# A change to a kernel

A Trainium2 kernel in Tile for eight cores. Each change is traced through the code before it is run; then its result is given, and at the end why.

## The inputs

From the reference program:

~~~python
D_MODEL = 1024
BATCH = 1
SEQ = 512
DEPTH = 1
CHUNK = 64
N_META = 16
LEAD_PAD = CHUNK - N_META
A_HEADS = 16
A_KV_HEADS = 4
A_GROUP = A_HEADS // A_KV_HEADS
A_HEAD_DIM = 64
WINDOW = 128
WINDOW_CHUNKS = WINDOW // CHUNK
G_HEADS = 8
G_DK = 128
G_DV = 128
CONV_K = 4
FFN_HIDDEN = -(-8 * D_MODEL // (3 * 256)) * 256
ALPHA = (2 * DEPTH) ** 0.25
BETA_INIT = (8 * DEPTH) ** -0.25
A_Q = A_HEADS * A_HEAD_DIM
A_KV = A_KV_HEADS * A_HEAD_DIM
G_QK = G_HEADS * G_DK
G_VW = G_HEADS * G_DV
SPLITS = (A_Q, A_KV, A_KV, G_QK, G_QK, G_VW, G_VW, G_HEADS, G_HEADS, D_MODEL, D_MODEL)
SPLIT_IDX = [int(i) for i in np.cumsum(SPLITS)[:-1]]
PROJ_WIDTH = int(sum(SPLITS))
CONV_CH = 2 * G_QK + G_VW
kernel_name = "hybrid_swa_sink_gdn_gated_merge_deepnorm"
_drawn_inputs = setup_float32
def setup_float32(seed: int = 0) -> dict:
    key = jax.random.key(0)
    ks = jax.random.split(key, 24)
    f32 = jnp.float32
    def nrm(k, shape, scale):
        return jax.random.normal(k, shape, f32) * scale
    dt = jnp.exp(jax.random.uniform(ks[9], (DEPTH, G_HEADS), f32, math.log(1e-3), math.log(1e-1)))
    return {
        'x': nrm(ks[0], (BATCH, SEQ, D_MODEL), 1.0),
        'meta': nrm(ks[1], (N_META, D_MODEL), 1.0),
        'ln_in_g': 1.0 + nrm(ks[2], (D_MODEL,), 0.02),
        'ln_in_b': nrm(ks[3], (D_MODEL,), 0.02),
        'w_in': nrm(ks[4], (DEPTH, D_MODEL, PROJ_WIDTH), D_MODEL ** -0.5),
        'b_in': nrm(ks[5], (DEPTH, PROJ_WIDTH), 0.02),
        'attn_sinks': nrm(ks[6], (DEPTH, A_HEADS), 1.0),
        'conv_w': nrm(ks[7], (DEPTH, CONV_K, CONV_CH), CONV_K ** -0.5),
        'a_log': jnp.log(jax.random.uniform(ks[8], (DEPTH, G_HEADS), f32, 1.0, 16.0)),
        'dt_bias': dt + jnp.log(-jnp.expm1(-dt)),
        'gdn_norm_g': 1.0 + nrm(ks[10], (DEPTH, G_DV), 0.02),
        'w_branch_a': nrm(ks[11], (DEPTH, A_Q, D_MODEL), BETA_INIT * A_Q ** -0.5),
        'w_branch_b': nrm(ks[12], (DEPTH, G_VW, D_MODEL), BETA_INIT * G_VW ** -0.5),
        'w_out': nrm(ks[13], (DEPTH, D_MODEL, D_MODEL), BETA_INIT * D_MODEL ** -0.5),
        'b_out': nrm(ks[14], (DEPTH, D_MODEL), 0.02),
        'ln1_g': 1.0 + nrm(ks[15], (DEPTH, D_MODEL), 0.02),
        'ln1_b': nrm(ks[16], (DEPTH, D_MODEL), 0.02),
        'w_ffn_in': nrm(ks[17], (DEPTH, D_MODEL, 2 * FFN_HIDDEN), D_MODEL ** -0.5),
        'w_ffn_out': nrm(ks[18], (DEPTH, FFN_HIDDEN, D_MODEL), BETA_INIT * FFN_HIDDEN ** -0.5),
        'ln2_g': 1.0 + nrm(ks[19], (DEPTH, D_MODEL), 0.02),
        'ln2_b': nrm(ks[20], (DEPTH, D_MODEL), 0.02),
    }
def setup_float32(seed=0):
    import zlib
    import numpy as np
    out = dict(_drawn_inputs(seed))
    spreads = {}
    factors = {'meta': 4.492,
     'ln_in_b': 2.799,
     'b_in': 8.0,
     'attn_sinks': 200.0,
     'gdn_norm_g': 27.684,
     'b_out': 3.285,
     'ln1_g': 2.746,
     'ln1_b': 2.758,
     'ln2_g': 22.744,
     'ln2_b': 23.696,
     'w_branch_a': 5.884}
    for name, (base, spread) in spreads.items():
        noise = np.random.default_rng([zlib.crc32(name.encode()), seed]).standard_normal(out[name].shape)
        drawn = base * np.exp(spread * noise) if base else spread * noise
        out[name] = __import__('jax').numpy.asarray(drawn.astype(out[name].dtype))
    for name, factor in factors.items():
        out[name] = (out[name] * factor).astype(out[name].dtype)
    return out
def setup_inputs():
    return {k: jnp.asarray(v).astype(jnp.bfloat16) for k, v in setup_float32(0).items()}
~~~

## The kernel

This version passes the check below. Parts that the changes do not touch are left out, as marked.

~~~python
from concourse import mybir
import concourse.bass as bass
BF = mybir.dt.bfloat16
F32 = mybir.dt.float32
AF = mybir.ActivationFunctionType
ALU = mybir.AluOpType
AX = mybir.AxisListType
GROUPS = [list(range(8))]
ALL = ("core_a", "core_b", "hbm")
ALPHA = 2.0 ** 0.25
NEG = -1.0e30
TAGS = {"w_k": ("w2k", 7), "w_v": ("w2k", 7), "w_q": ("w2k", 7), "w_aq": ("w2k", 7), "w_ga": ("w2k", 7), "w_gb": ("w2k", 7), "w_z": ("w2k", 7),
        "Y": ("Y", 4), "TT": ("TT", 4), "Tn": ("Tn", 2), "sg": ("sg", 2),
        "kTth": ("th", 2), "vTth": ("th", 2), "qTth": ("th", 2),
        "wakd": ("a2k", 3), "Qb": ("a2k", 3), "Pe": ("a2k", 3), "Pn": ("a2k", 3), "PT": ("a2k", 3),
        "tg": ("f2k", 2), "xc": ("f2k", 2), "y": ("f2k", 2),
        "w_branch_a": ("w16k", 1), "part": ("w16k", 1), "tmpA": ("t1", 2)}
def input_shard_spec():
    return {"w_ffn_out": (None, ALL, None), "x": (None, ALL, None), "meta": (ALL, None), "attn_sinks": (None, ALL),
            "dt_bias": (None, ALL), "a_log": (None, ALL)}
class Timed:
    LAT = {"PE": 0.2, "ACT": 0.15, "DVE": 0.15, "POOL": 0.15}
    def __init__(self, eng, name, clk, cur):
        self.eng, self.name, self.clk, self.cur = eng, name, clk, cur
    def cost(self, op, a, k):
# ... lines 26 to 36 left out
        if self.name == "ACT":
            cols = sum(hasattr(k.get(x), "free_size") for x in ("bias", "scale"))
            return 0.085 + 0.00072 * n + 0.093 * cols + (0.075 if "accum_out" in k else 0.0)
        if self.name == "DVE":
# ... lines 41 to 46 left out
    def __getattr__(self, op):
        f = getattr(self.eng, op)
        def call(*a, **k):
            r = f(*a, **k)
            start = max(self.clk[self.name], self.cur["ready"])
            self.clk[self.name] = start + self.cost(op, a, k)
            self.cur["fin"] = max(self.cur["fin"], self.clk[self.name] + self.LAT[self.name])
            return r
        return call
def kernel(tc, ins, outs):
    nc = tc.nc
    pid = nc.partition_id()
    with tc.sbuf_pool(name="sb", bufs=1) as sb, tc.psum_pool(name="ps", bufs=8) as psm, tc.manual_schedule():
        build(tc, nc, pid, ins, outs[0], sb, psm)
def build(tc, nc, pid, ins, out, sb, psm):
# ... lines 62 to 64 left out
    V, S, G, PE, LD = Timed(nc.vector, "DVE", clk, cur), Timed(nc.scalar, "ACT", clk, cur), Timed(nc.gpsimd, "POOL", clk, cur), Timed(nc.tensor, "PE", clk, cur), nc.sync
    uid = [0]
    def T(shape, dt=BF, name="t"):
        uid[0] += 1
        if name in TAGS:
            tag, n_ = TAGS[name]
            return sb.tile(shape, dt, name=f"{name}_{uid[0]}", tag=tag, bufs=n_)
        return sb.tile(shape, dt, name=f"{name}_{uid[0]}")
    def P(dt=F32, name="p"):
        uid[0] += 1
        return psm.tile([128, 512 if dt == F32 else 1024], dt, name=f"{name}_{uid[0]}", tag="bank")
    def mm(o, l, r, start=True, stop=True, **kw):
        return PE.matmul(o, l, r, start=start, stop=stop, **kw)
    def after(inst, on):
        tc.add_manual_dep(inst.ins, on.ins.name, mybir.DependencyInfo(mybir.DependencyClass.Sync, mybir.DependencyReason.DATA), reason="hold")
    cps = lambda o_, i_: S.copy(o_, i_)
    cpv = lambda o_, i_: V.tensor_copy(o_, i_)
    hA, hB = T([128, 8, 264], name="hA"), T([128, 8, 264], name="hB")
    rya, rgt, ybr = T([128, 8, 64], name="rya"), T([128, 8, 128], name="rgt"), T([128, 8, 64], name="ybr")
# ... lines 84 to 98 left out
    with tc.collective(replica_groups=GROUPS, shared_outs=list(dsts.values()), sems=len(dsts)) as cc:
        sem = dict(zip(dsts, cc.sems))
        def send(key, src, **pat):
            inc = cc.remote_dma_broadcast_einops(dsts[key], src, remote_sem=sem[key], **pat)
            cc.wait_inc(sem[key], inc, acquire=[dsts[key]])
        xa = T([66, 1024], name="xa")
        rl = T([16, 128], name="rl")
# ... lines 106 to 115 left out
        S.dma_start(out=xa[64:66, :], in_=ins["meta"][:, :])
        S.dma_start(out=rl[0:8, :], in_=ins["ln_in_g"].rearrange("(k p) -> k p", p=128))
        S.dma_start(out=rl[8:16, :], in_=ins["ln_in_b"].rearrange("(k p) -> k p", p=128))
        S.dma_start(out=r1[:, 66:67], in_=ins["dt_bias"][:, :])
        S.dma_start(out=r1[:, 67:68], in_=ins["a_log"][:, :])
        ident = T([128, 128], BF, "ident")
        G.affine_select(ident[:], onesb[:], pattern=[[-1, 128]], compare_op=ALU.is_equal, fill=0.0, base=0, channel_multiplier=1)
        G.dma_start(out=ra[0:4, :], in_=b_in[0, 1536:1536 + 4096].rearrange("(k c) -> k c", c=1024)[:, bass.ds(pid * 128, 128)])
        G.dma_start(out=ra[4:16, :], in_=ins["conv_w"][0].rearrange("j (k c) -> j k c", c=1024)[:, :, bass.ds(pid * 128, 128)])
        G.dma_start(out=r1[:, 0:64], in_=b_in[0:1, bass.ds(kv * 64 + 1280, 64)])
        with nc.allow_non_contiguous_dma(reason="single values"):
            G.dma_start(out=r1[:, 64:66].unsqueeze(2), in_=b_in[0:1, 5632:5648].rearrange("o (a c) -> o a c", c=8)[:, :, bass.ds(pid, 1)])
        def wsrc(off, width):
            return w_in[0, :, bass.ds(off, width)].rearrange("(k p) c -> p k c", p=128)
        def wload(col0, name):
            t_ = T([128, 8, 128], name=name)
            return t_, LD.dma_start(out=t_[:], in_=wsrc(pid * 128 + col0, 128))
        w_k, _ = wload(2560, "w_k")
# ... lines 134 to 151 left out
        for n_ in "kvq":
# ... lines 153 to 155 left out
        def spin(n, w=512):
            for _ in range(n):
                mm(warm[:, 0:w], wz[:, 0:128], wz[:, 0:w])
# ... lines 159 to 168 left out
        S.activation(lv[:, 0:1], mv[:, 1:2], AF.Ln, bias=eps5[0:66, :])
        S.activation(lv[:, 1:2], lv[:, 0:1], AF.Exp, scale=-0.5)
        cl = T([128, 16], F32, "cl")
        V.tensor_copy(cl[:], pl[:, 0:16])
# ... lines 173 to 179 left out
        for hf in range(2):
            tmpA = T([128, 2, 66], F32, "tmpA")
            k0 = 4 * hf
            V.tensor_tensor(tmpA[:], px[2 * hf][:, 0:132].rearrange("p (k t) -> p k t", k=2), cl[:, k0:k0 + 2].unsqueeze(2).to_broadcast([128, 2, 66]), ALU.mult)
            V.tensor_tensor(hs[hf][:, 0:2, :], tmpA[:], cl[:, 8 + k0:10 + k0].unsqueeze(2).to_broadcast([128, 2, 66]), ALU.add)
            for k in range(2):
                last_hs = S.activation(hs[hf][:, 2 + k, :], px[2 * hf + 1][:, k * 66:(k + 1) * 66], AF.Identity, bias=cl[:, 10 + k0 + k:11 + k0 + k], scale=cl[:, 2 + k0 + k:3 + k0 + k])
        send("hA", hs[0][:].rearrange("p k t -> p (k t)"), repeat="R p f -> S p R f")
        send("hB", hs[1][:].rearrange("p k t -> p (k t)"), repeat="R p f -> S p R f")
        hv = [h[:].rearrange("p r (k t) -> p k r t", k=4) for h in (hA, hB)]
        def H(k):
            return hv[k // 4][:, k % 4]
        def hall(k):
            return H(k)[:, :, 0:64]
        def hmeta(k):
            return H(k)[:, :, 64:66]
        def htok(k, r_):
            return H(k)[:, r_, 0:64]
        hmr = T([128, 8, 128], name="hmr")
        def hmr_copy():
            for kh in range(2):
                V.tensor_copy(hmr[:, 4 * kh:4 * kh + 4, :].rearrange("p k (c r m) -> p k c r m", c=8, m=2),
                              hv[kh][:, :, :, 64:66].unsqueeze(2).to_broadcast([128, 4, 8, 8, 2]))
# ... lines 203 to 216 left out
        U = T([128, 128], BF, "U")
        G.affine_select(U[:], onesb[:], pattern=[[1, 128]], compare_op=ALU.is_ge, fill=0.0, base=0, channel_multiplier=-1)
        SL = T([128, 128], BF, "SL")
# ... lines 220 to 222 left out
        def blockdiag(b, name):
            t_ = T([128, 128], BF, name)
            n = 128 // b
            G.affine_select(t_[:].rearrange("p (a b) -> p a b", b=b), onesb[:].rearrange("p (a b) -> p a b", b=b),
                            pattern=[[-b, n], [0, b]], compare_op=ALU.is_ge, fill=0.0, base=0, channel_multiplier=1)
            G.affine_select(t_[:].rearrange("p (a b) -> p a b", b=b), t_[:].rearrange("p (a b) -> p a b", b=b),
                            pattern=[[b, n], [0, b]], compare_op=ALU.is_ge, fill=0.0, base=b - 1, channel_multiplier=-1)
            return t_
# ... lines 231 to 235 left out
        w_q, _ = wload(1536, "w_q")
        w_aq, _ = wload(0, "w_aq")
# ... lines 238 to 246 left out
        w_ga, _ = wload(5648, "w_ga")
        w_gb, _ = wload(6672, "w_gb")
        w_z, _ = wload(4608, "w_z")
# ... lines 250 to 252 left out
        def wfull(name):
            t_ = T([128, 8, 1024], name=name)
            for k in range(0, 8, 2):
                pieces.append(LD.dma_start(out=t_[:, k:k + 2, :], in_=ins[name][0, k * 128:(k + 2) * 128, :].rearrange("(k p) c -> p k c", p=128)))
            return t_
        Wa = wfull("w_branch_a")
        Wb = wfull("w_branch_b")
        Wo = wfull("w_out")
        wfg = T([128, 8, 352], name="wfg")
        wfu = T([128, 8, 352], name="wfu")
        for k in range(0, 8, 4):
            for w_, o_ in ((wfg, 0), (wfu, 2816)):
                pieces.append(LD.dma_start(out=w_[:, k:k + 4, :], in_=ins["w_ffn_in"][0, k * 128:(k + 4) * 128, bass.ds(pid * 352 + o_, 352)].rearrange("(k p) c -> p k c", p=128)))
        wfo = T([128, 3, 1024], name="wfo")
# ... lines 267 to 272 left out
        rows_ = []
        for i_, n_ in enumerate(("g", "b")):
            for hf in range(2):
                rows_.append(LD.dma_start(out=gb1[hf * 64:(hf + 1) * 64, i_, :], in_=ins["ln1_" + n_][0, hf * 512:(hf + 1) * 512].partition_broadcast(64)))
# ... lines 277 to 279 left out
        def half(k, s):
            return H(k)[:, 4 * s:4 * s + 4, :]
        pk2 = [P(name="pk") for _ in range(2)]
        def proj_k_part(s, ks):
            for k in ks:
                mm(pk2[s][:, 0:264], w_k[:, k, :], half(k, s), start=(k == 0), stop=(k == 7))
# ... lines 286 to 302 left out
        KEEP = {"m": 0, "f": 1, "d": 2}
        PEN = {0: 0.0, 1: 0.05, 2: 0.1, 3: 0.15, 4: 0.2}
        due = {}
        def spawn(gen, prio, indep=False):
            th_ = dict(gen=gen, prio=prio, indep=indep, ready=cur["fin"], name=gen.__name__)
            r_ = next(gen)
            th_["eng"], th_["cond"] = (r_, None) if isinstance(r_, str) else r_
            threads.append(th_)
        def put(k_, v_=True):
            sh[k_] = v_
            cur["puts"].append(k_)
        def rel(b_, n=1):
            cur["rels"] += [b_] * n
        def B(b_, name, dt=F32):
            free.sort()
            free.pop(0)
            return P(dt, name)
        def got(*keys, bank=None, n=1):
            def cond():
                if any(k_ not in sh_t for k_ in keys):
                    return None
                c_ = max([sh_t[k_] for k_ in keys] + [0.0])
                if bank is not None:
                    if len(free) < n + KEEP[bank]:
                        return None
                    c_ = max(c_, sorted(free)[n - 1])
                return c_
            return cond
        def run():
            while threads:
                best = None
                for th_ in threads:
# ... lines 335 to 339 left out
                    late = th_["indep"] and at >= due.get(th_["name"], 99.0)
                    key = max(rd, at) + (-0.02 if late else PEN[th_["prio"]])
                    if best is None or key < best[0]:
                        best = (key, rd, th_)
                assert best is not None, [(t_["gen"].__name__, t_["eng"]) for t_ in threads]
                _, rd, th_ = best
# ... lines 346 to 352 left out
                cur.update(ready=rd, fin=rd, puts=[], rels=[])
                r_ = next(th_["gen"], None)
                for k_ in cur["puts"]:
                    sh_t[k_] = cur["fin"]
# ... lines 357 to 363 left out
        def on_act():
            return max(clk["ACT"], cur["ready"]) <= max(clk["DVE"], cur["ready"])
        def cpa(o_, i_):
            (cps if on_act() else cpv)(o_, i_)
        def bc4(c_):
            return c_.unsqueeze(2).to_broadcast([128, 4, 128])
        def r4(p_):
            return p_[:, 0:512].rearrange("p (t c) -> p t c", t=4)
        def tl(a, t):
            return a[:, 16 + t * 128:16 + (t + 1) * 128]
        def evac_half(n_, s, ps, bcol, on_act):
            src = ps[:, 0:264].rearrange("p (r t) -> p r t", t=66)
            d_ = bufs[n_][:, 19 + 256 * s:19 + 256 * (s + 1)].rearrange("p (r t) -> p r t", t=64)
            m_ = bufs[n_][:, 3 + 8 * s:11 + 8 * s].rearrange("p (r t) -> p r t", t=2)
            if on_act:
                S.activation(d_, src[:, :, 0:64], AF.Identity, bias=bcol)
                S.activation(m_, src[:, :, 64:66], AF.Identity, bias=bcol)
            else:
                V.tensor_scalar(d_, src[:, :, 0:64], bcol, None, ALU.add)
                V.tensor_scalar(m_, src[:, :, 64:66], bcol, None, ALU.add)
        def proj_k():
            for s in range(2):
                yield "PE"
                proj_k_part(s, range(4, 8))
                put(f"k{s}", pk2[s])
        def conv_silu(n_, jc, out_, b_, prio):
            th = T([128, 528], name=out_ + "th")
            o_ = T([128, 528], name=out_)
            fin_ = cur["fin"]
            for s in range(2):
                spawn(conv_half(n_, jc, out_, b_, s, th, o_), prio)
                threads[-1]["ready"] = fin_
            sh[out_ + "_"] = o_
            yield "DVE", got(out_ + "0", out_ + "1")
            put(out_, o_)
        def conv_half(n_, jc, out_, b_, s, th, o_):
            c_ = slice(264 * s, 264 * s + 264)
            yield "PE", got(bank=b_)
            p_ = B("f", "pc")
            for j in range(4):
                mm(p_[:, 0:264], dg[:, j * 3 + jc, :], bufs[n_][:, 264 * s + j:264 * s + j + 264], start=(j == 0), stop=(j == 3))
            yield "ACT", got("tbl")
            S.activation(th[:, c_], p_[:, 0:264], AF.Tanh, scale=0.5)
            yield "DVE"
            V.scalar_tensor_tensor(o_[:, c_], th[:, c_], 1.0, p_[:, 0:264], ALU.add, ALU.mult)
            rel("f")
            put(f"{out_}{s}")
        def gbcast(mask, p_):
            for t in range(4):
                sl = slice(t * 128, (t + 1) * 128)
                for i in range(2):
                    mm(p_[:, sl], lah[:, i, t:t + 1].to_broadcast([128, 128]), U[:], start=(i == 0), stop=False)
                mm(p_[:, sl], ident[:], mask[:], start=False)
# ... lines 417 to 427 left out
        def decay():
# ... lines 429 to 432 left out
            yield "ACT"
            S.activation(sm[:, 6, :], sm[:, 5, :], AF.Exp, scale=-1.0)
            S.activation(sm[:, 7, :], sm[:, 6, :], AF.Ln, bias=1.0)
            S.activation(sm[:, 1, :], sm[:, 0, :], AF.Exp)
# ... lines 437 to 441 left out
            yield "DVE"
            V.scalar_tensor_tensor(sm[:, 8, :], xa_, 0.0, sm[:, 7, :], ALU.max, ALU.add)
            V.tensor_scalar(la, sm[:, 8, :], ea[:], -1.0, ALU.mult, ALU.mult)
            V.tensor_copy(lah[:, 0, :], la)
# ... lines 446 to 449 left out
            pgv = pg[:, 0:15].rearrange("p (a t) -> p a t", t=5)
            for a, m_ in enumerate((U, SL, onesb)):
                for i in range(2):
                    mm(pgv[:, a, 0:4], m_[:], lah[:, i, 0:4], start=(i == 0), stop=(i == 1))
# ... lines 454 to 460 left out
            V.tensor_scalar(gcol[:, 1, :], gcol[:, 0, :], -1.0, None, ALU.mult)
            V.tensor_scalar(sm[:, 2, :], sm[:, 1, :], 1.0, None, ALU.add)
            V.reciprocal(beta, sm[:, 2, :])
            put("gcol")
# ... lines 465 to 471 left out
            for h_ in range(2):
                yield "ACT"
                for t in (2 * h_, 2 * h_ + 1):
                    S.activation(Dm[:, t, :], pE[:, t * 128:(t + 1) * 128], AF.Exp, bias=gcol[:, 0, t:t + 1], scale=-1.0)
                put(f"Dm{h_}")
            yield "ACT"
            S.activation(Dmm[:], pg[0:16, 16:32], AF.Exp, bias=gcol[0:16, 0, 4:5], scale=-1.0)
            rel("m", 2)
            put("Dmm")
        def decay_T():
            yield "PE", got("Dm1", bank="f")
            pET = B("f", "pET", BF)
            for t in range(4):
                PE.transpose(pET[:, t * 128:(t + 1) * 128], Dm[:, t, :], ident[:])
            yield "DVE"
            V.tensor_tensor(DmT[:], r4(pET), ident[:].unsqueeze(1).to_broadcast([128, 4, 128]), ALU.add)
            rel("f")
            put("DmT")
# ... lines 490 to 504 left out
        def keys_k():
# ... lines 506 to 525 left out
            ve = T([128, 5], F32, "ve")
            V.tensor_scalar(ve[:], pss[:, 0:5], 4e-6, None, ALU.add)
            V.reciprocal(sm[:, 13, :], ve[:])
            V.scalar_tensor_tensor(cN, sm[:, 13, :], -1.0, beta, ALU.mult, ALU.mult)
# ... lines 530 to 538 left out
            NM = T([16, 1, 16], name="NM")
# ... lines 540 to 545 left out
        def k_norm(ve):
            yield "POOL"
            r = T([128, 5], F32, "r")
            G.tensor_tensor(r[:], ve[:], mhalf[:, 0:5], ALU.pow)
            put("r")
            yield "DVE"
            V.scalar_tensor_tensor(cV, beta, 0.5, r[:], ALU.mult, ALU.mult)
            put("cV")
        VK = T([128, 4, 256], name="VK")
# ... lines 555 to 591 left out
        AT = T([128, 4, 128], name="AT")
        eqc = T([128, 4], F32, "eqc")
        def q_nat():
# ... lines 595 to 621 left out
            yield "DVE"
            V.tensor_scalar(eqc[:], pqq[:, 0:4], 4e-6, 1.28e-4, ALU.add, ALU.mult)
            rel("f")
            put("eqc")
# ... lines 626 to 639 left out
        def dense_full(names, who="dense_full"):
            for n_, w, t_ in names:
                due[who] = t_
                yield "PE", got("wakd" if n_ == "ak" else "cb", bank="d")
                p_ = B("d", "p" + n_)
                for k in range(8):
                    if k:
                        due[who] = t_ + k * 0.5
                        yield "PE"
                    mm(p_[:], w[:, k, :], hall(k), start=(k == 0), stop=(k == 7))
                put(n_, p_)
# ... lines 651 to 657 left out
        def pool_early():
            yield "POOL"
            for b in (8, 16, 32, 64):
                offm[b] = T([128, 128], BF, f"off{b}")
                G.tensor_tensor(offm[b][:], bd[2 * b][:], bd[b][:], ALU.subtract)
            put("offs")
            yield "POOL"
            G.tensor_copy(wakd[:].rearrange("p k (r c) -> p k r c", r=2), w_ak[:].unsqueeze(2).to_broadcast([128, 8, 2, 64]))
            put("wakd")
            yield "POOL"
            G.memset(Qb[:].rearrange("p a b c -> p (a b c)"), 0.0)
            put("Qb0")
        def scale_row():
            yield "POOL", got("Vw")
            G.tensor_scalar(rw[:], rw[:], 1.0 / ALPHA, None, ALU.mult)
            put("rwscaled")
# ... lines 674 to 686 left out
        def meta_keys():
            yield "PE", got("wakd", "cb", bank="f")
            pakm = B("f", "pakm")
            for k in range(8):
                mm(pakm[:, 0:16], wakd[:, k, :], hmeta(k), start=(k == 0), stop=(k == 7))
            mm(pakm[:, 16:18], onesb[0:1, :], r1[:, 68:70])
            yield "DVE"
            V.tensor_scalar(akT[:, 0:16], pakm[:, 0:16], cb[:, 3:4], None, ALU.add)
            for hh in range(2):
                V.tensor_copy(snk[hh * 64:(hh + 1) * 64, :], pakm[hh * 64:(hh + 1) * 64, 16 + hh:17 + hh])
            rel("f")
            put("akm")
        Pe = T([128, 8, 144], name="Pe")
        mx, nmx, sme = (T([128, 8], F32, x) for x in ("mx", "nmx", "sme"))
        def scores(gch):
            n, g0 = len(gch), gch[0]
            yield "PE", got("akT", "akm", bank="f")
            psc = B("f", "psc")
            for i, c in enumerate(gch):
                lq = Qb[:, c, :, :].rearrange("p a b -> p (a b)")
                o_ = i * 144
# ... lines 708 to 718 left out
            V.tensor_scalar(nmx[:, g0:g0 + n], mx[:, g0:g0 + n], snk[:], -1.0, ALU.max, ALU.mult)
            for i, c in enumerate(gch):
                yield "ACT", got("tbl")
                S.activation(Pe[:, c, :], psc[:, i * 144:(i + 1) * 144], AF.Exp, bias=nmx[:, c:c + 1], accum_out=sme[:, c:c + 1])
            rel("f")
            put(f"Pe{g0}")
        def attention():
            for hh in range(2):
                yield "ACT", got("aq", "cb", "Qb0")
                sl = slice(hh * 64, (hh + 1) * 64)
                S.activation(Qb[sl, :, hh, :], sh["aq"][sl, :].rearrange("p (c q) -> p c q", q=64), AF.Identity, bias=hb[sl, 2:3], scale=0.125)
            rel("d")
            yield "ACT", got("ak")
# ... lines 732 to 738 left out
            den, rden = T([128, 8], F32, "den"), T([128, 8], F32, "rden")
            V.tensor_tensor(den[:], es[:], sme[:], ALU.add)
            V.reciprocal(rden[:], den[:])
            Pn, Pm = T([128, 8, 128], name="Pn"), T([128, 8, 16], name="Pm")
            yield "DVE"
            for E_, h4 in ((V, slice(0, 5)), (G, slice(5, 8))):
                E_.tensor_tensor(Pn[:, h4, :], Pe[:, h4, 16:144], rden[:, h4].unsqueeze(2).to_broadcast([128, h4.stop - h4.start, 128]), ALU.mult)
            V.tensor_tensor(Pm[:], Pe[:, :, 0:16], rden[:].unsqueeze(2).to_broadcast([128, 8, 16]), ALU.mult)
# ... lines 747 to 773 left out
        def branches():
            yield "PE", got("gb", "rya", "ybr", bank="f", n=2)
            for h_ in range(2):
                for gi, (n_, W_, recv) in ((1, ("b", Wb, ybr)), (0, ("a", Wa, rya))):
# ... lines 778 to 786 left out
        def gated(n_, h_, pb_, gi):
# ... lines 788 to 793 left out
            else:
                o_ = T([128, 4, 64], F32, "mb")
                for q_ in range(2) if h_ else (None,):
                    qs = slice(0, 4) if q_ is None else slice(2 * q_, 2 * q_ + 2)
                    hs_ = slice(4 * h_ + qs.start, 4 * h_ + qs.stop)
                    V.tensor_tensor(o_[:, qs, :], pb_[:, 0:256].rearrange("p (a c) -> p a c", c=64)[:, qs, :], rgt[:, hs_, gi * 64:(gi + 1) * 64], ALU.mult)
                    V.tensor_tensor(mg[:, hs_, :], m_[:, qs, :], o_[:, qs, :], ALU.add)
                rel("f")
                put(f"mg{h_}")
        pmx = {}
        def residual(e_):
            yield "PE", got("rwscaled", "ybn1" if e_ else "mq0", bank="f")
            pmx[e_] = B("f", "pmx")
            for hf in range(2):
                rr_ = slice(hf * 64, (hf + 1) * 64)
                mm(pmx[e_][rr_, 0:256], onesb[0:1, 0:64], rw[:, hf * 512 + e_ * 256:hf * 512 + (e_ + 1) * 256], stop=False)
                for j in range(2):
                    mm(pmx[e_][rr_, j * 128:(j + 1) * 128], hs[hf][:, 2 * e_ + j, 0:64], ident[:], start=False, stop=False)
        def gate_z():
            yield "ACT", got("z", "cb", "tbl")
            pz = sh["z"]
            tz, zb, zs = (T([128, 512], name=x) for x in ("tz", "zb", "zs"))
            S.activation(tz[:], pz[:], AF.Tanh, bias=hb[:, 3:4], scale=0.5)
            yield "DVE"
            V.tensor_scalar(zb[:], pz[:], hb[:, 4:5], hb[:, 5:6], ALU.mult, ALU.add)
            rel("d")
            yield "DVE"
            V.scalar_tensor_tensor(zs[:], tz[:], 1.0, zb[:], ALU.add, ALU.mult)
            put("zs", zs)
        def gates():
            for gi, n_ in enumerate(("ga", "gb")):
                yield "ACT", got(n_, "cb", "tbl")
                tg = T([128, 512], F32, "tg")
                S.activation(tg[:], sh[n_][:], AF.Tanh, bias=hb[:, gi:gi + 1], scale=0.5)
                rel("d")
                yield "DVE"
                V.tensor_scalar(sgt[:, :, gi, :], tg[:].rearrange("p (s c) -> p s c", c=64), 0.5 / ALPHA, 0.5 / ALPHA, ALU.mult, ALU.add)
            send("rgt", sgt[:].rearrange("p s a c -> p s (a c)"), rearrange="R p S f -> S p R f")
            cur["fin"] += 1.2
            put("rgt")
        offm = {}
        def off_blocks(key, R, n, NT):
            b = 8
            while b < R:
                yield "POOL", got("offs")
                o_ = T([R, n, R], name=f"offT{b}")
                G.tensor_tensor(o_[:], NT[:], offm[b][0:R, 0:R].unsqueeze(1).to_broadcast([R, n, R]), ALU.mult)
                put(f"off{key}_{b}", o_)
                b *= 2
        def inverse(key, R, n, Nn, lead):
            I_ = ident[0:R, 0:R]
            W_ = n * R
            cp0, cp1 = (cpv, cps) if lead else (cps, cpv)
            e0 = "DVE"
            def bc(m_):
                return m_[0:R, 0:R].unsqueeze(1).to_broadcast([R, n, R])
            def v3(p_):
                return p_[0:R, 0:W_].rearrange("p (n c) -> p n c", n=n)
            def cols():
                return [(i, slice(i * R, (i + 1) * R)) for i in range(n)]
            def two():
                return B("m", "pi"), B("m", "pi")
# ... lines 856 to 863 left out
            V.tensor_tensor(P1T[:], v3(pt_), bc(bd[8]), ALU.mult)
            V.tensor_tensor(A1T[:], P1T[:], bc(ident), ALU.add)
            cps(NT[:], v3(pt_))
            rel("m")
            spawn(off_blocks(key, R, n, NT), 1)
            yield "PE", got(bank="m", n=2)
            pa, pb = two()
# ... lines 871 to 885 left out
            Y, TT = T([R, n, R], name="Y"), T([R, n, R], name="TT")
            V.tensor_tensor(Y[:], v3(pa), bc(ident), ALU.add)
            cps(TT[:], v3(pb))
            rel("m", 2)
            b = 8
            while True:
# ... lines 892 to 901 left out
                if not last:
                    Tn = T([R, n, R], name="Tn")
                    cp0(Tn[:], v3(pa))
                    cp1(TT2[:], v3(pb))
                    rel("m", 2)
                    TT = TT2
                else:
                    cpa(TT2[:], v3(pb))
                    rel("m")
                    put(f"TT{key}", TT2)
                    return
                yield "PE", got(f"off{key}_{b}", bank="m")
                pa = B("m", "pi")
                for i, c in cols():
                    mm(pa[0:R, c], sh[f"off{key}_{b}"][:, i, :], Tn[:, i, :])
                yield "DVE"
                Y = T([R, n, R], name="Y")
                V.tensor_tensor(Y[:], v3(pa), bc(ident), ALU.add)
                rel("m")
                b *= 2
        uw, mq_, pos = {}, {}, {}
        ybn = T([128, 4, 128], name="ybn")
        oss = T([128, 4], F32, "oss")
        junk = T([128, 128], F32, "junk")
        def tile_ops(t):
            yield "PE", got(f"TT{t // 2}", "V", "K", bank="m")
            p_ = B("m", "puw")
            mm(p_[:, 0:256], sh[f"TT{t // 2}"][:, t % 2, :], VK[:, t, :])
            yield "ANY"
            uw[t] = T([128, 256], name="uw")
            cpa(uw[t][:], p_[:, 0:256])
            rel("m")
            put(f"uw{t}")
            yield "PE", got("qn", "AT", bank="m")
            p2 = B("m", "pml")
            if t < 3:
                mm(p2[:, 0:128], uw[t][:, 128:256], Kd[:, t, :])
            mm(p2[:, 128:256], qn[:, t, :], ident[:], stop=False)
            mm(p2[:, 128:256], uw[t][:, 128:256], AT[:, t, :], start=False)
            yield "ANY"
            mq = mq_[t] = T([128, 256], name="mq")
            lo = 0 if t < 3 else 128
            cpa(mq[:, lo:256], p2[:, lo:256])
            rel("m")
            put(f"mq{t}")
        def scan():
            yield "PE", got("TT2", "V", "K", bank="m")
            pu = B("m", "pum")
            mm(pu[0:16, 0:128], sh["TT2"][:, 0, :], Vm[:])
            yield "ACT"
            um = T([16, 128], name="um")
            S.copy(um[:], pu[0:16, 0:128])
            rel("m")
            yield "PE", got(bank="m")
            pS = B("m", "pS")
            mm(pS[:, 0:128], Kdm[:], um[:])
            yield "ACT"
            St = T([128, 128], name="S0")
            S.copy(St[:], pS[:, 0:128])
            rel("m")
            for t in range(4):
                yield "PE", got(f"uw{t}", f"mq{t}", bank="m", n=2 if t < 3 else 1)
                if t < 3:
                    pS = B("m", "pS")
                    mm(pS[:, 0:128], Kd[:, t, :], uw[t][:, 0:128], stop=False)
                    mm(pS[:, 0:128], mq_[t][:, 0:128], St[:], start=False)
                po = pos[t] = B("m", "po")
                mm(po[:, 0:128], AT[:, t, :], uw[t][:, 0:128], stop=False)
                mm(po[:, 0:128], mq_[t][:, 128:256], St[:], start=False)
                spawn(outputs(t), 1 if t < 3 else 0)
                threads[-1]["ready"] = cur["fin"]
                if t < 3:
                    yield "DVE"
                    S2 = T([128, 128], name="S")
                    V.scalar_tensor_tensor(S2[:], St[:], eg[:, 2, t:t + 1], pS[:, 0:128], ALU.mult, ALU.add)
                    St = S2
                    rel("m")
        def outputs(t):
            yield "ACT"
            S.activation(junk[:], pos[t][:, 0:128], AF.Square, accum_out=oss[:, t:t + 1])
            yield "DVE", got("eqc")
            ve_ = T([128, 1], F32, "ve2")
            V.scalar_tensor_tensor(ve_[:], oss[:, t:t + 1], 1.0 / 128, eqc[:, t:t + 1], ALU.mult, ALU.add)
            yield "POOL"
            fr = T([128, 1], F32, "fr")
            G.tensor_tensor(fr[:], ve_[:], mhalf[:, 0:1], ALU.pow)
            yield "DVE"
            V.tensor_scalar(ybn[:, t, :], pos[t][:, 0:128], fr[:], None, ALU.mult)
            rel("m")
            put(f"ybn{t}")
        amod = T([128, 16], BF, "amod")
        sel = T([128, 2, 32], BF, "sel")
        am64, am32 = T([128, 64], F32, "am64"), T([128, 32], F32, "am32")
        selq = T([128, 4, 64], BF, "selq")
        pair2, pair4 = (T([128, 128], F32, x) for x in ("pair2", "pair4"))
        am8 = T([128, 128], F32, "am8")
        am4, pairq = T([64, 16], F32, "am4"), T([64, 64], F32, "pairq")
        def tail_consts():
            yield "DVE", got("uw3")
            V.tensor_reduce(amod[:], ident[:].rearrange("p (r a) -> p a r", a=16), axis=AX.X, op=ALU.max)
            V.memset(sel[:], 0.0)
            for i in range(2):
                V.tensor_copy(sel[:, i, i * 16:(i + 1) * 16], amod[:])
            yield "DVE"
            V.tensor_reduce(am64[:], ident[:].rearrange("p (r a) -> p a r", a=64), axis=AX.X, op=ALU.max)
            V.tensor_scalar(pair2[:].rearrange("p (r a) -> p r a", a=64), am64[:].unsqueeze(1).to_broadcast([128, 2, 64]), 1.0 / 1024, None, ALU.mult)
            yield "DVE"
            yield "DVE"
            V.tensor_scalar(am8[:], bd[8][:], 1.0 / 1024, None, ALU.mult)
            yield "DVE"
            V.tensor_reduce(am32[:], ident[:].rearrange("p (r a) -> p a r", a=32), axis=AX.X, op=ALU.max)
            V.tensor_scalar(pair4[:].rearrange("p (r a) -> p r a", a=32), am32[:].unsqueeze(1).to_broadcast([128, 4, 32]), 1.0 / 1024, None, ALU.mult)
        ybs = T([128, 8, 64], name="ybs")
        def merge_yb():
            yield "PE", got("ybn0", bank="f")
            pyb = B("f", "pyb", BF)
            for t in range(4):
                if t:
                    yield "PE", got(f"ybn{t}")
                PE.transpose(pyb[:, t * 128:(t + 1) * 128], ybn[:, t, :], ident[:])
            yield "DVE", got("zs")
            V.tensor_tensor(ybs[:].rearrange("p s c -> p (s c)"), pyb[:, 0:512], sh["zs"][:], ALU.mult)
            rel("f")
            send("ybr", ybs[:], rearrange="R p S f -> S p R f")
            cur["fin"] += 1.2
            put("ybr")
        cur.update(ready=0.0, fin=0.0)
        spawn(decay(), 0)
        spawn(proj_k(), 0, indep=True)
        spawn(keys_k(), 0)
        spawn(tail_consts(), 4)
        spawn(dense(), 3, indep=True)
        spawn(dense_full((("z", w_z, 28.0), ("ga", w_ga, 32.0), ("gb", w_gb, 35.0))), 4, indep=True)
        spawn(pool_early(), 0)
        spawn(v_nat(), 1)
        spawn(q_nat(), 1)
        spawn(scale_row(), 1)
        spawn(columns(), 1)
        spawn(meta_keys(), 1)
        spawn(attention(), 2)
        for gch in ((0, 1, 2), (3, 4, 5), (6, 7)):
            spawn(scores(gch), 2)
        spawn(gate_z(), 2)
        spawn(gates(), 2)
        spawn(scan(), 0)
        for t in range(4):
            spawn(tile_ops(t), 0)
        spawn(merge_yb(), 0)
        spawn(branches(), 1)
        for e_ in range(2):
            spawn(residual(e_), 3)
        run()
        S.preload_act_table_set("abs_reciprocal_sqrt_and_small")
        for e_, ks in ((0, range(4)), (1, range(4)), (0, range(4, 6)), (0, range(6, 8)), (1, range(4, 8))):
            for k in ks:
                for hf in range(2):
                    mm(pmx[e_][hf * 64:(hf + 1) * 64, 0:256], mg[:, k, :], Wo[:, k, hf * 512 + e_ * 256:hf * 512 + (e_ + 1) * 256], start=False, stop=(k == 7))
        warm = P(name="warm2")
        xn1 = T([128, 512], BF, "xn1")
        e1 = T([128, 2, 2], F32, "e1")
        for e_ in range(2):
            S.activation(xn1[:, e_ * 256:(e_ + 1) * 256], pmx[e_][:, 0:256], AF.Square, accum_out=e1[:, e_, 1:2])
            V.tensor_reduce(e1[:, e_, 0:1], pmx[e_][:, 0:256], axis=AX.X, op=ALU.add)
        ms1 = P(name="pm1")
        spin(4, 128)
        for e_ in range(2):
            mm(ms1[:, 0:2], pair2[:], e1[:, e_, :], start=(e_ == 0), stop=(e_ == 1))
        rr1 = T([128, 3], F32, "rr1")
        V.tensor_scalar(rr1[:, 0:1], ms1[:, 0:1], ms1[:, 0:1], ms1[:, 1:2], ALU.mult, ALU.subtract)
        S.activation(rr1[:, 2:3], rr1[:, 0:1], AF.Abs_reciprocal_sqrt, bias=epsa[:], scale=-1.0)
        S.preload_act_table_set("silu_and_others")
        xc = [T([128, 256], F32, "xc") for _ in range(2)]
        for e_ in range(2):
            V.scalar_tensor_tensor(xc[e_][:], pmx[e_][:, 0:256], ms1[:, 0:1], gb1[:, 0, e_ * 256:(e_ + 1) * 256], ALU.subtract, ALU.mult)
        spin(16, 128)
        ph = [P(BF, "ph") for _ in range(2)]
        h1s = [T([128, 8, 32], name="h1s") for _ in range(2)]
        for e_ in range(2):
            V.scalar_tensor_tensor(xn1[:, e_ * 256:(e_ + 1) * 256], xc[e_][:], rr1[:, 2:3], gb1[:, 1, e_ * 256:(e_ + 1) * 256], ALU.mult, ALU.add)
            for j in range(2):
                PE.transpose(ph[e_][:, j * 128:(j + 1) * 128], xn1[:, (2 * e_ + j) * 128:(2 * e_ + j + 1) * 128], ident[:])
        def kk(k):
            return ((k % 4) // 2) * 4 + (k // 4) * 2 + k % 2
        for g in range(2):
            for e_ in range(2):
                src = ph[e_][:, 0:256].rearrange("p (j h t) -> p h j t", j=2, h=2)[:, :, :, g * 32:(g + 1) * 32]
                V.tensor_copy(h1s[g][:, 4 * e_:4 * e_ + 4, :].rearrange("p (h j) t -> p h j t", h=2), src)
                if g == 0:
                    send(f"h10{e_}", h1s[0][:, 4 * e_:4 * e_ + 4, :].rearrange("p k t -> p (k t)"), repeat="R p f -> S p R f")
        send("h11", h1s[1][:].rearrange("p k t -> p (k t)"), repeat="R p f -> S p R f")
        spin(20, 128)
        V.tensor_reduce(am4[:], ident[0:64, 0:64].rearrange("p (t q) -> p t q", q=4), axis=AX.X, op=ALU.max)
        V.tensor_scalar(pairq[:].rearrange("p (t q) -> p t q", q=4), am4[:].unsqueeze(2).to_broadcast([64, 16, 4]), 1.0 / 1024, None, ALU.mult)
        G.memset(selq[:].rearrange("p q f -> p (q f)"), 0.0)
        for q in range(4):
            G.tensor_copy(selq[:, q, :].rearrange("p (t q) -> p t q", q=4)[:, :, q], amod[:])
        h1q = T([128, 2, 2, 64], name="h1q")
        for i in range(2):
            for j in range(2):
                for e_ in range(2):
                    G.tensor_copy(h1q[:, i, j].rearrange("p (t h e) -> p e h t", h=2, e=2)[:, e_],
                                  h1s[1][:].rearrange("p (e h j) t -> p e j h t", h=2, j=2)[:, e_, j, :, i * 16:(i + 1) * 16])
        act = [T([128, 3, 256], name="act") for _ in range(2)]
        part_ = T([128, 2, 2, 1024], name="part")
        part = [part_[:, g] for g in range(2)]
        h1v = {}
        for k in range(8):
            h1v[0, k] = flat[0][:, (kk(k) // 4) * 1024:(kk(k) // 4 + 1) * 1024].rearrange("p (r k i a) -> p k i r a", r=8, k=4, i=2)[:, kk(k) % 4]
            h1v[1, k] = flat[1].rearrange("p (r k i a) -> p k i r a", r=8, k=8, i=2)[:, kk(k)]
        order = sorted(range(8), key=kk)
        def ffn_in(g, f, first=None, between=None):
            R = 128 if f < 2 else 96
            fs = slice(f * 128, f * 128 + R)
            pgg, puu = P(name="pgg"), P(name="puu")
            for n_, k in enumerate(order):
                mm(pgg[0:R, 0:256], wfg[:, k, fs], h1v[g, k], start=(n_ == 0), stop=(n_ == 7))
            sg = T([128, 256], F32, "sg")
            if first is not None:
                first()
            S.activation(sg[0:R, :], pgg[0:R, 0:256], AF.Silu)
            for n_, k in enumerate(order):
                mm(puu[0:R, 0:256], wfu[:, k, fs], h1v[g, k], start=(n_ == 0), stop=(n_ == 7))
            if between is not None:
                between()
            V.tensor_tensor(act[g][0:R, f, :], puu[0:R, 0:256], sg[0:R, :], ALU.mult)
        def ffn_out(g, i, part_=None, pf_=None):
            pf_ = pf_ or [P(name="pf") for _ in range(2)]
            for fs in ((0, 1), (2,)) if part_ is not None else ((0, 1, 2),):
                if part_ is not None and part_ != (2 in fs):
                    continue
                for hf in range(2):
                    for f in fs:
                        R = 128 if f < 2 else 96
                        mm(pf_[hf][:], act[g][0:R, f, i * 128:(i + 1) * 128], wfo[0:R, f, hf * 512:(hf + 1) * 512], start=(f == 0), stop=(f == 2))
                    if 2 in fs:
                        d_ = part[g][:, i, hf * 512:(hf + 1) * 512]
                        if hf if not g else i:
                            V.tensor_scalar(d_, pf_[hf][:], 1.0 / ALPHA, None, ALU.mult)
                        else:
                            S.activation(d_, pf_[hf][:], AF.Copy, scale=1.0 / ALPHA)
                        if g and i:
                            send(f"pr11{hf}", d_, rearrange="R (S a) c -> S (R a) c")
            if part_ == 0:
                return pf_
            if g and not i:
                send("pr10", part[1][:, 0], rearrange="R (S a) c -> S (R a) c")
            elif i and not g:
                send("pr0", part[0].rearrange("p i c -> p (i c)"), rearrange="R (S a) c -> S (R a) c")
        def res_a():
            pfin = P(name="pfin")
            for q in range(4):
                qs = slice(q * 32, (q + 1) * 32)
                for j in range(2):
                    mm(pfin[qs, j * 128:(j + 1) * 128], h1s[0][:, kk(2 * q + j), :], ident[:], start=(j == 0), stop=False, tile_position=(0, q * 32))
            return pfin
        def sum_a(pfin):
            for i in range(2):
                for q in range(4):
                    mm(pfin[q * 32:(q + 1) * 32, 0:256], sel[:, i, :], prc[0][:, i, q * 256:(q + 1) * 256], start=False, stop=(i == 1), tile_position=(0, q * 32))
        def res_b(i):
            pfin = P(name="pfin")
            for j in range(2):
                mm(pfin[0:64, j * 128:(j + 1) * 128], h1q[:, i, j], ident[:], start=(j == 0), stop=False)
            return pfin
        def sum_b(i, pfin, qs):
            for q in qs:
                mm(pfin[0:64, 0:256], selq[:, q, :], prc[1][:, i, q * 256:(q + 1) * 256], start=False, stop=(q == 3))
        def norm(key, pfin, R, pairm, on_act):
            src = pfin[0:R, 0:256]
            gb = gb2[0 if R == 128 else 1]
            yb_ = T([R, 256], BF, "yb_")
            e_ = T([R, 2], F32, "e")
            S.activation(yb_[:], src, AF.Square, accum_out=e_[:, 1:2])
            if on_act:
                S.activation(yb_[:], src, AF.Copy, accum_out=e_[:, 0:1])
            else:
                V.tensor_reduce(e_[:, 0:1], src, axis=AX.X, op=ALU.add)
            yield
            pm_ = P(name="pmh")
            mm(pm_[0:R, 0:2], pairm[:], e_[:])
            yield
            rr = T([R, 3], F32, "rr")
            V.tensor_scalar(rr[:, 0:1], pm_[0:R, 0:1], pm_[0:R, 0:1], pm_[0:R, 1:2], ALU.mult, ALU.subtract)
            if on_act:
                S.activation(rr[:, 2:3], rr[:, 0:1], AF.Abs_reciprocal_sqrt, bias=epsa[0:R, :], scale=-1.0)
            else:
                V.tensor_scalar(rr[:, 1:2], rr[:, 0:1], -1.0, 1e-5 / ALPHA ** 2, ALU.mult, ALU.add)
                G.tensor_tensor(rr[:, 2:3], rr[:, 1:2], mhalf[0:R, 0:1], ALU.pow)
            y = T([R, 256], F32, "y")
            V.scalar_tensor_tensor(y[:], src, pm_[0:R, 0:1], gb[0:R, 0, :], ALU.subtract, ALU.mult)
            yield
            V.scalar_tensor_tensor(yb_[:], y[:], rr[:, 2:3], gb[0:R, 1, :], ALU.mult, ALU.add)
            yield lambda: send(key, yb_[:], repeat="R p f -> S p R f")
        for f in range(3):
            ffn_in(0, f)
        pf0 = [ffn_out(0, i, part_=0) for i in range(2)]
        for i in range(2):
            ffn_out(0, i, part_=1, pf_=pf0[i])
        ffn_in(1, 0)
        pa_ = res_a()
        na = norm("fi0", pa_, 128, pair4, False)
        ffn_in(1, 1, lambda: sum_a(pa_), lambda: next(na))
        ffn_in(1, 2, lambda: next(na), lambda: next(na))
        next(na)()
        ffn_out(1, 0)
        S.preload_act_table_set("abs_reciprocal_sqrt_and_small")
        ffn_out(1, 1)
        pb_ = [res_b(i) for i in range(2)]
        warm = P(name="warm3")
        spin(6, 128)
        sum_b(0, pb_[0], range(4))
        n0 = norm("fi10", pb_[0], 64, pairq, True)
        n1 = norm("fi11", pb_[1], 64, pairq, True)
        next(n0)
        sum_b(1, pb_[1], (0, 1))
        sum_b(1, pb_[1], (2, 3))
        next(n1)
        next(n0)
        next(n0)
        next(n1)
        next(n0)()
        next(n1)
        next(n1)()
        for q in range(4):
            LD.dma_start(out=out[0].rearrange("(r g t) (q c) -> g q t r c", r=8, g=2, q=4)[0, q], in_=fin[0][q * 32:(q + 1) * 32, :, :])
        for i in range(2):
            (LD if i else nc.scalar).dma_start(out=out[0].rearrange("(r g i t) (q c) -> g i t q r c", r=8, g=2, i=2, q=4)[1, i].rearrange("t q r c -> (t q) r c"), in_=dsts[f"fi1{i}"])
~~~

## The check

Each version is built for the chip and then run in the instruction-level simulator with its race detector on. The run must end, and the outputs must be finite and agree with the reference within bounds. A version can fail by a data race, a semaphore race, a deadlock, NaN or inf, wrong values, a read of memory that it has not written, or a refusal by the build. The simulator fills memory that was never written with NaN and refuses most reads of bytes that still belong to an earlier tile. Tile gives a tile its slot at its first write; tiles of one tag take their slots in the order in which the code first writes them, while other ready work may be reordered; a deadlock over slots is found when the kernel is built.

## Change 1, to the kernel above

~~~diff
--- before.py
+++ after.py
@@ -1101,6 +1101,7 @@
                 for e_ in range(2):
                     G.tensor_copy(h1q[:, i, j].rearrange("p (t h e) -> p e h t", h=2, e=2)[:, e_],
                                   h1s[1][:].rearrange("p (e h j) t -> p e j h t", h=2, j=2)[:, e_, j, :, i * 16:(i + 1) * 16])
+        wfx = T([128, 8, 128], name="wfx")
         act = [T([128, 3, 256], name="act") for _ in range(2)]
         part_ = T([128, 2, 2, 1024], name="part")
         part = [part_[:, g] for g in range(2)]
@@ -1109,21 +1110,36 @@
             h1v[0, k] = flat[0][:, (kk(k) // 4) * 1024:(kk(k) // 4 + 1) * 1024].rearrange("p (r k i a) -> p k i r a", r=8, k=4, i=2)[:, kk(k) % 4]
             h1v[1, k] = flat[1].rearrange("p (r k i a) -> p k i r a", r=8, k=8, i=2)[:, kk(k)]
         order = sorted(range(8), key=kk)
+        G.tensor_copy(wfx[:, :, 0:96], wfg[:, :, 256:352])
+        G.tensor_copy(wfx[:, :, 96:128], wfu[:, :, 320:352])
         def ffn_in(g, f, first=None, between=None):
-            R = 128 if f < 2 else 96
-            fs = slice(f * 128, f * 128 + R)
+            fs = slice(f * 128, f * 128 + 128)
             pgg, puu = P(name="pgg"), P(name="puu")
             for n_, k in enumerate(order):
-                mm(pgg[0:R, 0:256], wfg[:, k, fs], h1v[g, k], start=(n_ == 0), stop=(n_ == 7))
+                mm(pgg[:, 0:256], wfg[:, k, fs], h1v[g, k], start=(n_ == 0), stop=(n_ == 7))
             sg = T([128, 256], F32, "sg")
             if first is not None:
                 first()
-            S.activation(sg[0:R, :], pgg[0:R, 0:256], AF.Silu)
+            S.activation(sg[:], pgg[:, 0:256], AF.Silu)
             for n_, k in enumerate(order):
-                mm(puu[0:R, 0:256], wfu[:, k, fs], h1v[g, k], start=(n_ == 0), stop=(n_ == 7))
+                mm(puu[:, 0:256], wfu[:, k, fs], h1v[g, k], start=(n_ == 0), stop=(n_ == 7))
             if between is not None:
                 between()
-            V.tensor_tensor(act[g][0:R, f, :], puu[0:R, 0:256], sg[0:R, :], ALU.mult)
+            V.tensor_tensor(act[g][:, f, :], puu[:, 0:256], sg[:], ALU.mult)
+        def ffn_in_rest():
+            pgg = [P(name="pgg") for _ in range(2)]
+            sg = [T([128, 256], F32, "sg") for _ in range(2)]
+            for g in range(2):
+                for n_, k in enumerate(order):
+                    mm(pgg[g][:, 0:256], wfx[:, k, :], h1v[g, k], start=(n_ == 0), stop=(n_ == 7))
+                S.activation(sg[g][0:96, :], pgg[g][0:96, 0:256], AF.Silu)
+                V.tensor_tensor(act[g][64:96, 2, :], pgg[g][96:128, 0:256], sg[g][64:96, :], ALU.mult)
+            puu = P(name="puu")
+            for n_, k in enumerate(order):
+                for g in range(2):
+                    mm(puu[g * 64:(g + 1) * 64, 0:256], wfu[:, k, 256:320], h1v[g, k], start=(n_ == 0), stop=(n_ == 7))
+            for g in range(2):
+                V.tensor_tensor(act[g][0:64, 2, :], puu[g * 64:(g + 1) * 64, 0:256], sg[g][0:64, :], ALU.mult)
         def ffn_out(g, i, part_=None, pf_=None):
             pf_ = pf_ or [P(name="pf") for _ in range(2)]
             for fs in ((0, 1), (2,)) if part_ is not None else ((0, 1, 2),):
@@ -1190,10 +1206,11 @@
             y = T([R, 256], F32, "y")
             V.scalar_tensor_tensor(y[:], src, pm_[0:R, 0:1], gb[0:R, 0, :], ALU.subtract, ALU.mult)
             yield
-            V.scalar_tensor_tensor(yb_[:], y[:], rr[:, 2:3], gb[0:R, 1, :], ALU.mult, ALU.add)
+            (G if key == "fi10" else V).scalar_tensor_tensor(yb_[:], y[:], rr[:, 2:3], gb[0:R, 1, :], ALU.mult, ALU.add)
             yield lambda: send(key, yb_[:], repeat="R p f -> S p R f")
-        for f in range(3):
+        for f in range(2):
             ffn_in(0, f)
+        ffn_in_rest()
         pf0 = [ffn_out(0, i, part_=0) for i in range(2)]
         for i in range(2):
             ffn_out(0, i, part_=1, pf_=pf0[i])
@@ -1201,9 +1218,11 @@
         pa_ = res_a()
         na = norm("fi0", pa_, 128, pair4, False)
         ffn_in(1, 1, lambda: sum_a(pa_), lambda: next(na))
-        ffn_in(1, 2, lambda: next(na), lambda: next(na))
+        pf1 = ffn_out(1, 0, part_=0)
+        next(na)
+        next(na)
         next(na)()
-        ffn_out(1, 0)
+        ffn_out(1, 0, part_=1, pf_=pf1)
         S.preload_act_table_set("abs_reciprocal_sqrt_and_small")
         ffn_out(1, 1)
         pb_ = [res_b(i) for i in range(2)]
~~~

### Trace

1. The diff, hunk by hunk.
 - New SBUF tile `wfx` [128, 8, 128] bf16 (2048 bytes per partition, own tag).
 - Two Pool copies fill it: columns 0:96 from `wfg[:, :, 256:352]`, columns 96:128 from `wfu[:, :, 320:352]`.
 - `ffn_in` loses `R`; it covers 128 features on partitions 0:128.
 - New `ffn_in_rest`: two `pgg` banks, two `sg` tiles, one `puu` bank, and `act[g][0:96, 2, :]` for both g.
 - `norm`: the final `scalar_tensor_tensor` moves to Pool for key `fi10`.
 - Driver: `range(2)`, then `ffn_in_rest()`; `ffn_in(1, 2)` is gone; `ffn_out(1, 0)` is split into parts 0 and 1 with `next(na)` calls between.

2. Is the packing of `wfx` right? Chunk 2 holds features 256 to 351, 96 of them. Output partitions 0:96 of `pgg[g]` are gate features 256..351. Partitions 96:128 are up features 320..351, which are local 64..95. The product `act[g][64:96, 2, :]` takes `pgg[g][96:128]` (up 64..95) times `sg[g][64:96]` (silu of gate 64..95): matched. `puu[g*64:(g+1)*64]` comes from `wfu[:, k, 256:320]`, up local 0..63, times `sg[g][0:64]` into `act[g][0:64, 2, :]`: matched. The two writes tile 0:96 exactly, and `ffn_out` reads `act[g][0:R, f, ...]` with R = 96 for f = 2 against `wfo[0:96, 2]`. Partitions 96:128 of `act[g][:, 2]` are never written and never read; likewise `sg[g][96:128]`.

3. Who writes `wfx` before its first read? The two `G.tensor_copy` lines stand before the calls and cover 0:96 and 96:128, all 128 columns of all eight k. Their sources come from the `wfg`/`wfu` loads, which write all 352 columns. Both operands are SBUF, which Pool can access. The PE read takes a Tile dependency on Pool. In front of them on Pool stand the `h1q` copies, which wait on DVE's `h1s[1]`; nothing there waits on PE work that follows. The delay is only time.

4. Do the two interleaved groups in `puu` spoil each other? For n_ = 0, g = 0 issues `start` on partitions 0:64 (quadrants 0, 1), then g = 1 issues `start` on 64:128 (quadrants 2, 3). By the Trainium skill's PSUM page, the zero region is the bank times the written quadrants, so the second start leaves the first group's bits alone. At k positions 1 to 6 both accumulate, and at 7 both stop. The contraction is 128 rows, so there is one row tile and only the column tile differs, starting at 0 or 64. The output slice fixes that tile, and `pmx` is already written in these halves. Width 256 fp32 is 1024 bytes, inside one bank.

5. Are the shifted operands legal? `V.tensor_tensor(act[g][64:96, 2, :], pgg[g][96:128, 0:256], sg[g][64:96, :])` has one PSUM and one SBUF input. The skill's VectorE page ties the hang and the refusal to two SBUF inputs in different quadrants, which is not the case here. The starts 96 (32 lanes), 64 (32 lanes), 64 (64 lanes) and 0 (64 or 96 lanes) stay on quadrant boundaries and within 128. `puu[64:128]` with `sg[1][0:64]` to `act[1][0:64]` has the same form. PSUM is read by ACT and DVE, never by Pool.

6. Can ACT and DVE meet in one `pgg[g]` bank? ACT reads quadrants 0..2, DVE reads quadrant 3. DVE also needs `sg[g][64:96]`, which that very ACT instruction writes, so DVE runs after it. PE's next write to the bank comes through a new tile and waits for both readers.

7. Slots of `sg` (2). First writes: ffn_in(0,0) slot 0, ffn_in(0,1) slot 1, rest `sg[0]` slot 0, `sg[1]` slot 1, ffn_in(1,0), ffn_in(1,1). `sg[0]` needs the DVE product of ffn_in(0,0), earlier on DVE. ffn_in(1,0)'s `sg` needs the last `act[0][0:64]` product, also issued earlier and dependent only on `puu`. No cycle.

8. Banks (8). Rest takes `pgg`, `pgg`, `puu`; then `pf0` takes four. All tiles before those are freed by accesses already issued, among them `pgg`/`puu` of ffn_in(0,·), and `ph` and `warm2` earlier. Next come ffn_in(1,0) with two, `pfin`, and ffn_in(1,1) with two. Then `pf1` takes two and `pm_` one, with `pfin` live: at most four long-lived at that point. `pf1` stays open across the `pm_` matmul, but each is in its own bank, so `pm_`'s start clears nothing of `pf1`. No deadlock over slots.

9. Does the earlier read of `h1v[1, k]` have its data? `send("h11", ...)` with its `wait_inc` and `acquire` is issued before `ffn_in_rest`. Every core sends `h11` before any of its FFN matmuls, so PE's wait cannot close a cycle over cores. Where `flat` is defined is left out; ffn_in(1,0) and (1,1) still read `h1v[1, k]` later than the moved read, so the move extends no lifetime.

10. `ffn_out(1, 0, part_=0)`: for fs = (0, 1), `0 != False` is false, so it runs f = 0 (start) and f = 1; for fs = (2,), `0 != True` continues. It returns `pf_`. It reads `act[1][:, 0]` and `[:, 1]`, written by ffn_in(1,0) and (1,1). Part 1 skips (0, 1), runs f = 2 with start false and stop true, evacuates on ACT since `i` is 0, and sends `pr10` once. `act[1][0:96, 2]` was written in `ffn_in_rest`. The parameter `part_` shadows the tile `part_`, but the body uses the list `part`.

11. Yield count of `na`: between in ffn_in(1,1) reaches yield 1, and two `next(na)` reach yields 2 and 3; `next(na)()` reaches the lambda and sends `fi0`. The removed `ffn_in(1, 2)` supplied exactly those two. `sum_a` still precedes the first `next(na)`.

12. Pool `scalar_tensor_tensor` for `fi10`: `yb_`, `y`, `rr[:, 2:3]` and `gb` are used as SBUF operands; `yb_`, `y` and `rr` come from `T`, and `gb2`'s creation is left out. The PSUM operands (`src`, `pm_`) remain on DVE. Writers: DVE `y`, ACT `rr[:, 2:3]`; ACT's earlier scratch writes to `yb_` are ordered by Tile, as is the send after it. Whether Pool accepts this opcode is not stated by the Trainium skill. No printed line shows it on Pool, though two-tensor and scalar forms do run there. `Timed.cost` for Pool is left out.

13. Space: 2 KiB more of SBUF, with the total not fully printed; the large printed tiles stay well under the usable limit.

14. Weighing. No certain fault was met. The riskiest access is the shifted product from `pgg[g][96:128]`, closed by its single SBUF input and by the `wfx` copy of `wfu[:, :, 320:352]`. What remains open is a build refusal of the Pool `scalar_tensor_tensor`. The forecast is a pass.

Verdict before the run: it passes the check (chance of passing: 80 in 100).

### Result

The version was refused by the build.

~~~text
ValueError: I-1819: Engine Pool is invalid for TensorScalarPtr instruction. Must be DVE. A scalar_tensor_tensor runs only on the Vector engine (DVE), and the compiler refuses the program. Use nc.vector.scalar_tensor_tensor
~~~

## Trying a fix

Step 12 of the trace left this open. Message I-1819 answers it: Engine Pool is invalid for the TensorScalarPtr instruction, which must be on DVE. Only `(G if key == "fi10" else V)` in `norm` issues `scalar_tensor_tensor` on Pool; every other printed call uses `V`. That choice of engine must go back to `V`.

~~~diff
--- before.py
+++ after.py
@@ -1207,5 +1207,5 @@
             V.scalar_tensor_tensor(y[:], src, pm_[0:R, 0:1], gb[0:R, 0, :], ALU.subtract, ALU.mult)
             yield
-            (G if key == "fi10" else V).scalar_tensor_tensor(yb_[:], y[:], rr[:, 2:3], gb[0:R, 1, :], ALU.mult, ALU.add)
+            V.scalar_tensor_tensor(yb_[:], y[:], rr[:, 2:3], gb[0:R, 1, :], ALU.mult, ALU.add)
             yield lambda: send(key, yb_[:], repeat="R p f -> S p R f")
         for f in range(2):
~~~

The patched line is the one of the passing kernel, so `yb_` is again formed on DVE for all three keys and no Pool `scalar_tensor_tensor` remains. It adds no tile, bank or send. The risk is a second fault that the refusal hid: the shifted products in `ffn_in_rest`, the two groups sharing `puu`, or the 2 KiB of `wfx`. The trace's steps 4 and 5 and the bank counts speak for a pass. Chance of passing: 82 in 100.

The patched version passed the check.

The pass confirms that the engine choice for `fi10` was the only fault that the check met; it proves no hunk alone, and the patched version was not run on a chip. The patch cures the fault but gives up the move to Pool; the repacking of the FFN stays. The fused instruction must be on `V`. Splitting it into two `G.tensor_tensor` calls, a form that the kernel already issues on Pool, would be another way to mend the line; it was not tried here. No other printed line needs mending.

## Why change 1 failed

The deciding rule comes from the build: the opcode behind `scalar_tensor_tensor` is accepted on the Vector engine alone, wherever its operands lie. SBUF operands, which Pool can reach, therefore do not make it legal there. Only `n0 = norm("fi10", pb_[0], 64, pairq, True)` took the Pool arm. Before the change this line of `norm` was issued on `V` for all three keys, which is what protected it.

On a chip. The build refuses this version, so no program exists and nothing reaches a chip.

The trace in hindsight. Step 12 reached the deciding instruction and left it as an open question, and step 14 then forecast a pass. Step 12 said that "two-tensor and scalar forms do run there", which does not cover the fused form.

The printed code gave a strong hint. Every printed `scalar_tensor_tensor` of the passing kernel is issued as `V.`, in `conv_half`, `decay`, the line that sets `cN`, `k_norm`, `gate_z`, `scan`, `outputs`, the first normalisation and `norm`. The printed compute calls on Pool are `tensor_tensor`, `tensor_scalar`, `tensor_copy`, `memset` and `affine_select`. In `k_norm` and `outputs` only the power goes to `G`, while the fused product in `k_norm` stays on `V`. This pattern does not prove the rule, but it called for a lower chance than 80.

Step 7 is loose in one clause: the last `act[0][0:64]` product depends not only on `puu` but also on `sg[0][0:64]`, which the Silu in `ffn_in_rest` writes. That Silu is issued earlier too, so the conclusion that there is no cycle stands.

Steps 2 to 4 on the packing, step 10 on the split call and step 11 on the yield count agree with the code, and the patched version passed with those parts of the change in place.

To carry over. When a change moves an existing operation to another engine, check that the engine accepts that exact opcode, not only its operands' memories: here Pool takes `tensor_tensor`, but a `scalar_tensor_tensor` must be on the Vector engine.
